# A change to a kernel

A Trainium2 kernel in Tile. Each change is traced through the code before it is run; then its result is given, and at the end why.

## The inputs

From the reference program:

~~~python
D_MODEL = 2048
BATCH = 1
SEQ = 256
DEPTH = 2
N_EVEN = (DEPTH + 1) // 2
N_ODD = DEPTH // 2
SSD_WIDTH = D_MODEL
SSD_HEAD_DIM = 64
SSD_HEADS = SSD_WIDTH // SSD_HEAD_DIM
SSD_GROUPS = 4
SSD_STATE = 128
SSD_CONV = 4
SSD_CHUNK = 256
SSD_CONV_DIM = SSD_WIDTH + 2 * SSD_GROUPS * SSD_STATE
ATT_HEADS = 16
ATT_HEAD_DIM = 128
ATT_WIDTH = ATT_HEADS * ATT_HEAD_DIM
MOBA_BLOCK = 256
MOBA_TOPK = 3
MOBA_Q_CHUNK = 64
ROPE_THETA = 500000.0
ROPE_DIM = ATT_HEAD_DIM // 4
_Z_END = SSD_WIDTH
_XBC_END = _Z_END + SSD_CONV_DIM
_DT_END = _XBC_END + SSD_HEADS
_Q_END = _DT_END + ATT_WIDTH
_K_END = _Q_END + ATT_WIDTH
_V_END = _K_END + ATT_WIDTH
IN0_WIDTH = _V_END + ATT_WIDTH
SPLITS0 = (_Z_END, _XBC_END, _DT_END, _Q_END, _K_END, _V_END)
MIX0_WIDTH = SSD_WIDTH + ATT_WIDTH
S5_WIDTH = D_MODEL
S5_GROUP = 16
S5_GROUPS = S5_WIDTH // S5_GROUP
S5_STATE = 64
S5_SCAN_CHUNK = 128
S5_C_STD = 0.5
DEEPNORM_ALPHA = (2 * DEPTH) ** 0.25
DEEPNORM_BETA = (8 * DEPTH) ** -0.25
~~~

The reference program's inputs, by name, type and shape:

~~~text
x: float32 [1, 256, 2048]
in0_w: float32 [1, 2048, 13344]
conv_w: float32 [1, 4, 3072]
conv_b: float32 [1, 3072]
dt_bias: float32 [1, 32]
a_log: float32 [1, 32]
ssd_d: float32 [1, 32]
ssd_norm_g: float32 [1, 2048]
out0_w: float32 [1, 4096, 2048]
in1_w: float32 [1, 2048, 4096]
s5_lam_re: float32 [1, 128, 64]
s5_lam_im: float32 [1, 128, 64]
s5_log_dt: float32 [1, 128]
s5_b_re: float32 [1, 128, 64, 16]
s5_b_im: float32 [1, 128, 64, 16]
s5_c_re: float32 [1, 128, 16, 64]
s5_c_im: float32 [1, 128, 16, 64]
s5_d: float32 [1, 2048]
glu_w: float32 [1, 2048, 4096]
out1_w: float32 [1, 2048, 2048]
ln_g: float32 [2, 2048]
ln_b: float32 [2, 2048]
~~~

## The kernel

This version passes the check below. Parts that the changes do not touch are left out, as marked.

~~~python
import math
from collections import deque
from contextlib import ExitStack
import numpy as np
import concourse.bass as bass
from concourse import mybir
F32 = mybir.dt.float32
F32R = mybir.dt.float32r
AF = mybir.ActivationFunctionType
OP = mybir.AluOpType
PSUM = bass.MemoryType.PSUM
DRAM = bass.MemoryType.DRAM
P = 128
S = 256
D = 2048
KT = D // P
UK = 2
CU = KT // UK
HK = 4
HU = KT // HK
ALPHA = 4.0 ** 0.25
NKEEP = 6
NEND = 448
NFIRST = 4
WARM0 = 8
WARM1 = 14
WARM2 = 3
# ... lines 28 to 34 stand in the diff
        for s in FLOW if g else HEAD:
            names = [(g, s)] if s != "|" else [(g + 1, "p1")] * 2 * (g + 1 < GROUPS)
            for name in names:
                seen[name] = seen.get(name, -1) + 1
                out.append(name + (seen[name],))
    return out
STREAM = _stream()
EPS = 1e-5
NEG = -1e30
SCALE = 128.0 ** -0.5
MAGIC = 12582912.0
PI_C1 = 6.28125
PI_C2 = float(np.float16(2 * math.pi - PI_C1))
PI_C3 = 2 * math.pi - PI_C1 - PI_C2
PI_LIM = 3.1415925
SLOT = np.array([[8 * (q // 4) + 4 * (q % 2) + 2 * ((q // 2 % 2) ^ h) + q // 2 % 2 for q in range(64)] for h in range(2)])
GORDER = [16 * h + p + 8 * i for h in range(8) for p in range(8) for i in range(2)]
CONST = {}
PARAM = {}
def _fields(table, spec):
    at = 0
    for name, n in spec:
        table[name] = (at, at + n)
        at += n
    return at
NCONST = _fields(CONST, [("ident", 128), ("causal", 256), ("tril", 128), ("inside", 3),
                         ("kmask", 16), ("sgn", 2), ("rope", 128), ("sel", 32)])
NPARAM = _fields(PARAM, [("convw", 96), ("convb", 24), ("normg", 16), ("ln0g", 16), ("ln0b", 16),
                         ("ssdd", 32), ("dtb", 1), ("alog", 1), ("s5d", 64)])
def _constants():
    c = np.zeros((P, NCONST), np.float32)
    def put(name, a):
        lo, hi = CONST[name]
        c[: a.shape[0], lo:hi] = a.reshape(a.shape[0], -1)
    i = np.arange(P)
    put("ident", np.eye(P, dtype=np.float32))
    causal = np.zeros((P, 256), np.float32)
    causal[:, 128:] = np.where(i[None, :] <= i[:, None], 0.0, NEG)
    put("causal", causal)
    put("tril", (i[None, :] >= i[:, None]).astype(np.float32))
    put("inside", (i[:, None] % 4 + np.arange(1, 4)[None, :] < 4).astype(np.float32))
    put("kmask", ((i[:, None] % 4 == 3) & ((i[:, None] // 4) % 16 == np.arange(16)[None, :])).astype(np.float32))
    sg = np.where(i < 64, -1.0, 1.0).astype(np.float32)
    put("sgn", np.stack([sg, -sg], 1))
    inv = np.float32(500000.0) ** (-(np.arange(16, dtype=np.float32) * np.float32(2.0) / np.float32(32)))
    ang = np.arange(S, dtype=np.float32)[:, None] * inv[None, :].astype(np.float32)
    cos, sin = np.cos(ang).astype(np.float32).T, np.sin(ang).astype(np.float32).T
    put("rope", np.concatenate([cos, cos, -sin, sin], 0).T.reshape(2, P, 64).transpose(1, 0, 2))
    put("sel", np.tile(np.eye(32, dtype=np.float32), (2, 1)))
    return c
def _chunk(w):
    k, n = w.shape
    return w.reshape(k // (UK * P), UK, P, n // 512, 512).transpose(3, 0, 2, 1, 4).reshape(-1, P, UK * 512)
def _half(w):
    k, n = w.shape
    return w.reshape(k // (HK * P), HK, P, n // S, S).transpose(3, 0, 2, 1, 4).reshape(-1, P, HK * S)
def _layout(inp):
    f = {k: np.asarray(v) for k, v in inp.items()}
    x = f["x"][0]
    a = {}
    a["consts"] = _constants()
    a["xt"] = np.ascontiguousarray(x.T.reshape(KT, P, S).transpose(1, 0, 2))
    a["xn"] = np.ascontiguousarray(x.reshape(2, P, 4, 512).transpose(2, 1, 0, 3))
    w = f["in0_w"][0]
    z, xs, b, c, dt = w[:, :2048], w[:, 2048:4096], w[:, 4096:4608], w[:, 4608:5120], w[:, 5120:5152]
    q, k, v, g = (w[:, 5152 + 2048 * i : 7200 + 2048 * i] for i in range(4))
    a["wdt"] = np.ascontiguousarray(dt.reshape(KT, P, 32).transpose(1, 0, 2))
    cols = [_half(xs), _half(z)]
    for h in range(4):
        hs = slice(512 * h, 512 * h + 512)
        cols += [_chunk(q[:, hs]), _chunk(k[:, hs]), _chunk(v[:, hs]), _half(g[:, hs])]
    b, c = _chunk(b), _chunk(c)
    first = np.stack([b[:PAIRED], c[:PAIRED]], 1).reshape(-1, P, UK * 512)
    lead = first[:2].reshape(2, P, UK, 512).transpose(2, 1, 0, 3).reshape(UK, P, UK * 512)
    first = np.concatenate([lead, first[2:]], 0)
    a["wi0"] = np.concatenate([first, b[PAIRED:], c[PAIRED:]] + cols, 0)
    w = f["out0_w"][0].reshape(32, P, D)
    order = list(range(16, 28)) + list(range(16)) + list(range(28, 32))
    tail = list(range(16, 32)) + list(range(16))
    a["wo0"] = np.concatenate([_chunk(w[tail if c == 3 else order, :, 512 * c : 512 * c + 512].reshape(4096, 512)) for c in range(4)], 0)
# ... lines 115 to 118 left out
    first = [0, 1, 2, 3, 4, 5, 8, 9, 10, 11, 12, 13, 6, 7, 14, 15]
    w = _chunk(w.reshape(D, 4096))
    a["wglu"] = np.concatenate([w[first], w[16:]], 0)
    a["wo1"] = _chunk(f["out1_w"][0])
    a["lnr"] = np.stack([f["ln_g"][0], f["ln_b"][0], f["ln_g"][1], f["ln_b"][1]])
    pr = np.zeros((P, NPARAM), np.float32)
    def put(name, m):
        lo, hi = PARAM[name]
        pr[: m.shape[0], lo:hi] = m.reshape(m.shape[0], -1)
    ft = list(range(16, 24)) + list(range(16))
    put("convw", f["conv_w"][0].T.reshape(24, P, 4)[ft].transpose(1, 0, 2))
    put("convb", f["conv_b"][0].reshape(24, P)[ft].T)
    put("normg", f["ssd_norm_g"][0].reshape(16, P).T)
    put("ln0g", f["ln_g"][0].reshape(16, P).T)
    put("ln0b", f["ln_b"][0].reshape(16, P).T)
    put("ssdd", np.broadcast_to(f["ssd_d"][0], (P, 32)))
    put("dtb", f["dt_bias"][0][:, None])
    put("alog", f["a_log"][0][:, None])
    def two(m):
        m = np.broadcast_to(m, (128, 64))[GORDER]
        dup = np.concatenate([m.T, m.T], 0)
        pair = m[SLOT].transpose(0, 2, 1).reshape(P, 64)
        return np.concatenate([dup, pair, pair], 1)
    a["s5p"] = np.stack([two(f["s5_lam_re"][0]), two(f["s5_lam_im"][0]), two(f["s5_log_dt"][0][:, None])], 1)
    d = f["s5_d"][0].reshape(128, 16)[GORDER].reshape(64, 2, 16, 1).copy()
    d[1::2] = d[1::2, ::-1].copy()
    put("s5d", np.broadcast_to(d, (64, 2, 16, 4)).reshape(64, P).T)
    a["params"] = pr
    br, bi = (f[n][0][GORDER].transpose(1, 0, 2) for n in ("s5_b_re", "s5_b_im"))
    cr, ci = (f[n][0][GORDER].transpose(2, 0, 1) for n in ("s5_c_re", "s5_c_im"))
    bc = np.stack([np.concatenate([br, bi], 0), np.concatenate([bi, br], 0), np.concatenate([cr, ci], 0)], 1)
    bc = bc.reshape(P, 3, 16, 8, 16).transpose(2, 0, 1, 3, 4)
    cs = np.stack([m.transpose(1, 0, 2)[SLOT] for m in (cr, ci)], 2)
    cs = cs.transpose(0, 3, 2, 1, 4).reshape(P, 2, 16, 4, 16).transpose(2, 0, 1, 3, 4).reshape(16, P, 1, 8, 16)
    a["s5bc"] = np.ascontiguousarray(np.concatenate([bc, cs], 2))
    return a
def trunk(tc, io, out):
    nc = tc.nc
    V, A, G, T = nc.vector, nc.scalar, nc.gpsimd, nc.tensor
    count = [0]
    def nm(s):
        count[0] += 1
        return f"{s}_{count[0]}"
    with ExitStack() as top:
        enter = top.enter_context
        cst = enter(tc.tile_pool(name="cst", bufs=1))
        slot = enter(tc.tile_pool(name="slot", bufs=1))
        st = enter(tc.tile_pool(name="st", bufs=4))
        main = enter(tc.tile_pool(name="main", bufs=1, space=PSUM))
        dram = enter(tc.tile_pool(name="dram", bufs=1, space=DRAM))
        ct = cst.tile([P, NCONST], F32, name="consts")
        pt = cst.tile([P, NPARAM], F32, name="params")
        def C(name):
            lo, hi = CONST[name]
            return ct[:, lo:hi]
        def PR(name):
            lo, hi = PARAM[name]
            return pt[:, lo:hi]
        ident = C("ident")
        def aux():
            return auxp.tile([P, 512], F32, tag="aux", name=nm("aux"))
        def big(tag, shape, dt=F32):
            return slot.tile(shape, dt, tag=tag, name=nm(tag))
        units = []
        tail = {}
        for name in ("wi0", "wo0", "wi1"):
            units += [io[name][i] for i in range(io[name].shape[0])]
        chain = [len(units) + CU]
        units += [io["wglu"][i] for i in range(2 * CU)]
        held_raw = {}
        first = {}
        then = {}
        ahead = []
        start = len(units)
        place = {key: start + i for i, key in enumerate(STREAM)}
        sources = []
        for g in range(GROUPS):
            n1, n2 = ([io["wglu"][CU * (2 + 2 * g + c) + u] for u in range(CU)] for c in range(2))
            sources.append({"a": n1[0:2], "b": n2[0:2], "c": n2[2:4], "d": n1[2:4], "n1": n1[4:], "n2": n2[4:]})
        for g, s, k in STREAM:
# ... lines 199 to 205 stand in the diff
        for g in range(GROUPS):
# ... lines 207 to 222 stand in the diff
        nsplit = [0]
        early = {}
        loaded = []
        conv = []
        splits = {}
        keep = [None, range(0)]
        hold = [None, None]
        room = {}
        gpool = []
        blocks = {}
        added = []
        def prepare(*what):
            with ExitStack() as pin:
                if what[0] == 0:
                    pin.enter_context(tc.issue_after(tail["y"].ins))
                prepared(*what)
        def prepared(g, k, source, kind, name, by):
            if kind == "load":
                t = blocks[g, name, k] = gpool[0].tile([P, UK, 512], F32, tag="block", bufs=8, name=nm("block"))
                dst = t.rearrange("p k n -> p (k n)")
                if g == 0 and name == "a":
                    nc.gpsimd.dma_start(dst, source[by][k])
                else:
                    with tc.issue_after(loaded[-1].ins):
                        loaded.append(nc.sync.dma_start(dst, source[by][k]))
            elif kind == "add":
                with ExitStack() as pin:
                    if added:
                        pin.enter_context(tc.issue_after(added[-1].ins))
                    added.append(nc.gpsimd.dma_start(blocks[g, name, k].rearrange("p k n -> p (k n)"), source[by][k], accum_op=OP.add))
            else:
                V.tensor_tensor(blocks[g, name, k], blocks[g, name, k], blocks[g, by, k], op=OP.add)
        def split_to(i):
            while nsplit[0] <= min(i, len(units) - 1):
                n = nsplit[0]
                for what in first.get(n, ()):
                    prepare(*what)
                if n in early:
                    with tc.issue_after(loaded[-1].ins):
                        early.pop(n)()
                if n in held_raw:
                    raw = blocks[held_raw[n]]
                elif n in room:
                    raw = keep[0].tile([P, UK, 512], F32R, tag=room[n], name=nm("raw")).bitcast(F32)
                else:
                    raw = st.tile([P, UK, 512], F32, tag="raw", name=nm("raw"))
                if n < 2:
                    wh = st.tile([P, UK, 512], F32R, tag="wh", name=nm("wh"))
                    wl = st.tile([P, UK, 512], F32R, tag="wl", name=nm("wl"))
                    for k in range(UK):
                        if k == 0:
                            xpart(n)
                        for lo, hi in ((0, 256), (256, 512)) if n + k == 0 else ((0, 512),):
                            loaded.append(nc.sync.dma_start(raw[:, k, lo:hi], units[n][:, k * 512 + lo : k * 512 + hi]))
                            with tc.issue_after(conv[-2].ins):
                                conv.append(A.activation(wh[:, k, lo:hi], raw[:, k, lo:hi], AF.Copy))
                            with tc.issue_after(conv[-2].ins):
                                conv.append(V.tensor_tensor(wl[:, k, lo:hi], raw[:, k, lo:hi], wh[:, k, lo:hi].bitcast(F32), op=OP.subtract))
                    ready[n] = (wh, wl)
                    nsplit[0] += 1
                    continue
                if n not in held_raw:
                    with ExitStack() as pin:
                        if n >= chain[0]:
                            pin.enter_context(tc.issue_after(loaded[-1].ins))
                        loaded.append(nc.sync.dma_start(raw.rearrange("p k n -> p (k n)"), units[n]))
                pool, th, tl = (keep[0], f"wh{n % 8}", f"wl{n % 8}") if n in keep[1] else (st, "wh", "wl")
                wh = pool.tile([P, UK, 512], F32R, tag=th, name=nm("wh"))
                with ExitStack() as pin:
                    if hold[1] is not None:
                        pin.enter_context(tc.issue_after(hold[1]))
                    high = A.activation(wh, raw, AF.Copy)
                wl = pool.tile([P, UK, 512], F32R, tag=tl, name=nm("wl"))
                with ExitStack() as pin:
                    if hold[0] is not None:
                        pin.enter_context(tc.issue_after(hold[0]))
                    splits[n] = (loaded[-1], high, V.tensor_tensor(wl, raw, wh.bitcast(F32), op=OP.subtract))
                ready[n] = (wh, wl)
                for what in then.get(n, ()):
# ... lines 302 to 309 left out
        lastmm = []
        def run(job, ahead=2):
            with ExitStack() as pin:
                for ins in splits.get(min(unit[0] + ahead, nsplit[0] - 1), ()):
                    pin.enter_context(tc.issue_after(ins.ins))
                if tied[0] and lastmm:
                    pin.enter_context(tc.issue_after(lastmm[-1].ins))
# ... lines 317 to 336 left out
        def xmm(ps, o, wpair, j, hk, start, stop, free=False):
            (xh, xl, xx), k = hk
            wh, wl = wpair
            sl = slice(o * P, o * P + P)
            for i, (l, r) in enumerate(((xh, wh), (xh, wl), (xl, wh))):
                end = T.matmul(ps[o], l[:, k, sl], r[:, j, :], start=start and i == 0, stop=stop and i == 2, skip_group_check=free)
            lastmm[:] = [end]
            return end
        WHOLE = (((0, 1), (0, 1, 2)),)
        def wmm(ps, u, nu, hl, wpair, parts=WHOLE):
            pv = [p.rearrange("p (f n) -> p f n", n=S) for p in ps]
            wh, wl = wpair
            for part in parts:
# ... lines 350 to 356 left out
                for j, o in steps:
                    first, end = u == 0 and j == 0, u == nu - 1 and j == UK - 1
                    (xh, xl, xx), k = hl(u * UK + j)
                    sl = slice(o * P, o * P + P)
                    for i in terms:
                        l, r = ((wh, xh), (wh, xl), (wl, xh))[i]
                        T.matmul(pv[o // 2][:, o % 2, :], l[:, j, sl], r[:, k, :],
                                 start=first and i == 0 and o % 2 == 0, stop=end and i == 2 and o % 2 == 1,
                                 skip_group_check=True)
        def product(kind, hl, nu=CU, prelude=None, first=WHOLE):
            ps = banks()
            for u in range(nu):
# ... lines 369 to 372 left out
                if kind == "w":
                    wmm(ps, u, nu, hl, wpair, first if u == 0 else WHOLE)
                else:
                    last = u == nu - 1
                    steps = [(j, o) for o in range(2) for j in range(UK)] if last else [(j, o) for j in range(UK) for o in range(2)]
                    for j, o in steps:
                        xmm(ps, o, wpair, j, hl(u * UK + j), u == 0 and j == 0, last and j == UK - 1)
# ... lines 380 to 382 left out
        def product_wide(hl, dst, then, order=None):
            for h in range(2):
                ps = banks()
                for u in range(HU):
                    split_to(unit[0] + 3)
                    wh, wl = (w.rearrange("p a n -> p (a n)").rearrange("p (k n) -> p k n", k=HK) for w in ready.pop(unit[0]))
                    steps = [(j, o) for o in range(2) for j in range(HK)] if u == HU - 1 else [(j, o) for j in range(HK) for o in range(2)]
                    for j, o in steps:
                        first, end = u == 0 and j == 0, u == HU - 1 and j == HK - 1
                        (xh, xl, xx), k = hl(u * HK + j)
                        sl = slice(o * P, o * P + P)
                        T.matmul(ps[o], wh[:, j, sl], xx[:, k, :, :].rearrange("p a n -> p (a n)"), start=first, stop=False, skip_group_check=True)
                        lastmm[:] = [T.matmul(ps[o][:, S : 2 * S], wl[:, j, sl], xh[:, k, :], start=False, stop=end, skip_group_check=True)]
                    unit[0] += 1
                    pump(2 * HU - 1 - HU * h - u)
                def total(o, ps=ps, h=h):
                    to = dst()[:, 2 * h + o, :]
                    one, two = ps[o][:, 0:S], ps[o][:, S : 2 * S]
                    if order:
                        to = to.rearrange("p (s t c) -> p t s c", s=4, t=2)
                        one, two = (v.rearrange("p (t s c) -> p t s c", s=4, t=2) for v in (one, two))
                    A.activation(to, one, AF.Copy)
# ... lines 405 to 407 left out
                then(h)
        def product_pair(hl, between, after):
            pss = [banks(), banks()]
            for lo, hi in ((0, CU - 2), (CU - 2, CU)):
                for n, ps in enumerate(pss):
                    for u in range(lo, hi):
                        split_to(unit[0] + 3)
                        wpair = ready.pop(unit[0])
                        for j in range(UK):
                            for o in range(2):
                                xmm(ps, o, wpair, j, hl(u * UK + j), u == 0 and j == 0, u == CU - 1 and j == UK - 1)
# ... lines 419 to 424 left out
        def lead(pss, at, wpair, hk):
            (xh, xl, xx), k = hk
            wh, wl = wpair
            for n, ps in enumerate(pss):
                pv = [p.rearrange("p (f n) -> p f n", n=S) for p in ps]
                with ExitStack() as pin:
                    if at or n:
                        pin.enter_context(tc.issue_after(lastmm[-1].ins))
                    for terms, os in [(t, os) for os in ((range(2), range(2, 4)) if at + n == 0 else (range(4),)) for t in (((wh, xh), (wh, xl)), ((wl, xh),))]:
                        for o in os:
                            sl = slice(o * P, o * P + P)
                            for i, (l, r) in enumerate(terms):
                                lastmm[:] = [T.matmul(pv[o // 2][:, o % 2, :], l[:, n, sl], r[:, k, :],
                                                      start=at == 0 and l is wh and i == 0 and o % 2 == 0, stop=False, skip_group_check=True)]
        def product_two(hl, after):
            pss = [banks(), banks()]
            order = [(n, u) for u in range(PAIRED) for n in range(2)] + [(n, u) for n in range(2) for u in range(PAIRED, CU)]
            for at, (n, u) in enumerate(order):
                split_to(at + 3)
                parts = (((0, 1), (0, 1)), ((0, 1), (2,)))
                if at < 2:
                    lead(pss, at, ready.pop(at), hl(at))
# ... lines 447 to 452 left out
        def product_apart(hl, nu, nk, after, mid=None):
            ps = banks()
            cap = unit[0] + nu + (1 if mid else NFIRST - 1)
            for u in range(nu - nk):
                split_to(min(unit[0] + 3 + u, cap))
                wpair = ready.pop(unit[0])
                for j in range(UK):
                    for o in range(2):
                        xmm(ps, o, wpair, j, hl(u * UK + j), u == 0 and j == 0, False)
# ... lines 462 to 465 left out
            for o in range(2):
                for i in range(nk):
# ... lines 468 to 470 left out
                    with ExitStack() as pin:
                        if mid and o == 1 and i == nk - 1:
                            pin.enter_context(tc.issue_after(mid().ins))
                        for j in range(UK):
                            xmm(ps, o, ready[base + i], j, hl(u * UK + j), u == 0 and j == 0, u == nu - 1 and j == UK - 1)
# ... lines 476 to 487 left out
        def transpose4(dst, srcs):
            for i, s in enumerate(srcs):
                end = T.transpose(dst[:, i * P : i * P + P], s, ident)
# ... lines 491 to 493 left out
        def warm(n):
            px = aux()
            for i in range(n):
                T.matmul(px, idle[:, 0:1].to_broadcast([P, P]), idle.unsqueeze(1).to_broadcast([P, 8, 64]), start=i == 0, stop=i == n - 1)
# ... lines 498 to 509 left out
        with ExitStack() as l0:
# ... lines 511 to 518 left out
            def xpiece(i):
                def go():
                    xr = a4([P, UK, S])
                    nc.sync.dma_start(xr, io["xt"][:, UK * i : UK * i + UK, :])
                    ks = slice(UK * i, UK * i + UK)
# ... lines 524 to 546 left out
            def dt_mm():
# ... lines 548 to 553 left out
                for k in range(KT):
                    T.matmul(pdt, wdp[:, k, :], xh[:, k, :], start=k == 0, stop=False, skip_group_check=True)
                    T.matmul(pdt[:32], wdp[:, k, 0:32], xl[:, k, :], start=False, stop=k == KT - 1, skip_group_check=True)
# ... lines 557 to 559 left out
            def dt_jobs():
# ... lines 561 to 598 left out
                def turn():
# ... lines 600 to 602 left out
                    for t in range(2):
                        T.transpose(px[:, t * 32 : t * 32 + 32], dtv[:, t * P : t * P + P], ident[:32, :32])
                        T.transpose(px[:, 64 + t * 32 : 96 + t * 32], r[:, t * P : t * P + P], ident[:32, :32])
# ... lines 606 to 632 left out
            def cb_job(g):
                def go():
                    px = aux()
                    T.matmul(px[:, 0:256], bT[:, g, 0:P], cT[:, g, :], start=True, stop=True)
                    T.matmul(px[:, 256:384], bT[:, g, P:S], cT[:, g, P:S], start=True, stop=True)
# ... lines 638 to 720 left out
            def phasors(b):
                sl = slice(4 * b, 4 * b + 4)
                cs, p0, p1 = (c2([P, 2, 4, 64]) for _ in range(3))
# ... lines 724 to 728 left out
                while n < 64:
                    m = min(n, 63 - n)
                    for i, p in enumerate((p0, p1)):
                        G.tensor_tensor(p[:, :, :, 0:m], cs[:, :, :, 1 : m + 1],
                                        cs[:, i, :, n : n + 1].unsqueeze(1).to_broadcast([P, 2, 4, m]), op=OP.mult)
                    G.tensor_tensor(cs[:, 0, :, n + 1 : n + 1 + m], p0[:, 0, :, 0:m], p1[:, 1, :, 0:m], op=OP.subtract)
                    G.tensor_tensor(cs[:, 1, :, n + 1 : n + 1 + m], p0[:, 1, :, 0:m], p1[:, 0, :, 0:m], op=OP.add)
# ... lines 736 to 742 left out
            def block_jobs(b):
# ... lines 744 to 784 left out
                def pes():
# ... lines 786 to 794 left out
                    for n, (k, d) in enumerate(pair):
                        cv = d["cv"].rearrange("p (a i) m -> p a i m", i=2)
                        for a in range(4):
                            for i in range(2):
                                at = 64 * (i ^ (a % 2))
                                T.matmul(pk[at : at + 64, 64 * n + a * 16 : 64 * n + a * 16 + 16], d["ev"][:, a, 64 * i : 64 * i + 64], cv[:, a, i, :], start=True, stop=True)
# ... lines 801 to 823 left out
            def xs_jobs(ps, j):
# ... lines 825 to 835 left out
                jobs.extend({0: [cb_job(g) for g in range(4)], 1: dtj[3:] + [trig_job], 2: [table_job]}.get(j, []))
# ... lines 837 to 845 left out
            def head_jobs(k):
                d = couple[k % 2] = {}
                pair = (couple.get(0), d)
# ... lines 849 to 869 left out
                def apply():
                    y = d["y"] = aux()
                    ahead = d["w"]
                    for n, e in ((1, pair[1]), (0, pair[0])):
                        for part in range(2):
                            for i in range(2):
# ... lines 876 to 878 left out
                                with tc.issue_after(ahead.ins):
                                    if part:
                                        ahead = T.matmul(yo[:, 128:256], xs[:, 1, xc], e["df"][:, i, 256:384], start=False, stop=True)
                                    else:
                                        ahead = T.matmul(yo, xs[:, 0, xc], e["df"][:, i, 0:256], start=True, stop=False)
# ... lines 884 to 898 left out
            def rms_job():
                px = aux()[:, 0:S]
                T.matmul(px, ones, ssq, start=True, stop=True)
# ... lines 902 to 941 left out
            def attn_jobs(g, qT, kT, v, sg):
                for hp in range(2):
                    hold = {}
                    def score(i, hp=hp, hold=hold):
                        def go():
# ... lines 947 to 953 left out
                            T.matmul(px[:, 0:128], qT[:, h, 0:P], kT[:, h, 0:P], start=True, stop=True)
                            T.matmul(px[:, 128:384], qT[:, h, P:S], kT[:, h, :], start=True, stop=True)
# ... lines 956 to 977 left out
                    def pv(hp=hp, hold=hold):
                        pT = hold["pT"]
                        px = aux()
                        for i in range(2):
# ... lines 982 to 984 left out
                            T.matmul(po, v[:, 0, hs], pT[:, i, 0:256], start=True, stop=False)
                            T.matmul(po[:, 128:256], v[:, 1, hs], pT[:, i, 256:384], start=False, stop=True)
# ... lines 987 to 1056 left out
        with ExitStack() as lt:
            tp = lt.enter_context(tc.tile_pool(name="tp", bufs=1))
            keep[0], keep[1] = tp, range(unit[0] + 2 * CU - NKEEP, unit[0] + 2 * CU)
            for i in range(4):
                room[unit[0] + 2 * CU + NFIRST + i] = f"wh{(unit[0] + 2 * CU - NKEEP + i) % 8}"
# ... lines 1062 to 1096 left out
            def after0(ps, t):
                def first():
# ... lines 1099 to 1105 left out
                jobs.append(first)
# ... lines 1107 to 1116 left out
            def first_product():
# ... lines 1118 to 1121 left out
                def mm(u, t):
                    for j in range(UK):
                        end["i"] = xmm(ps, t, ready[base + u], j, x1hl(u * UK + j), u == 0 and j == 0, u == CU - 1 and j == UK - 1)
# ... lines 1125 to 1171 left out
        with ExitStack() as l1:
# ... lines 1173 to 1176 left out
            def w1(tag, shape, bufs=2, dt=F32):
                return (ws if tag in ("wt", "um", "rt", "p2") else wk).tile(shape, dt, tag=tag, bufs=bufs, name=nm(tag))
# ... lines 1179 to 1185 left out
            def u_first(ps):
                d = {}
                def take():
                    d["x"] = [w1("p1", [P, 2, 256]).rearrange("p a n -> p (a n)") for t in range(2)]
# ... lines 1190 to 1215 left out
            def ssm(b):
# ... lines 1217 to 1219 left out
                def load():
# ... lines 1221 to 1232 left out
                def enc():
                    px = d["x"] = sp.tile([P, 2, 512], F32, tag="enc", name=nm("enc"))
                    wt, u = d["w"], um[b // 2]
                    for q in range(2):
                        for r in range(2):
                            for e, i, at in tiles:
                                a = 2 * q + e
                                T.matmul(px[64 * at : 64 * at + 64, i, r * 128 + q * 64 : r * 128 + q * 64 + 64],
                                         wt[64 * i : 64 * i + 64, a * P + 64 * r : a * P + 64 * r + 64],
                                         u[64 * i : 64 * i + 64, 4 * b2 + a, :], start=True, stop=True)
                def turned(src):
                    p1, p2 = w1("p1", [P, 2, 256]), w1("p2", [P, 2, 256])
                    for p, t in ((p1, d["cos"]), (p2, d["sin"])):
# ... lines 1246 to 1251 left out
                    return p1, p2
                def rec1():
                    p1, p2 = turned(None)
                    V.tensor_tensor(p1[:, 0], p1[:, 0], p2[:, 1], op=OP.add)
                    V.tensor_tensor(p1[:, 1], p1[:, 1], p2[:, 0], op=OP.subtract)
                    d["p"] = p1
                def rec2():
# ... lines 1259 to 1262 left out
                    p1, p2 = turned(gt)
                    V.tensor_tensor(gt[:, 0], p1[:, 0], p2[:, 1], op=OP.subtract)
                    V.scalar_tensor_tensor(gt[:, 1], p1[:, 1], -1.0, p2[:, 0], op0=OP.mult, op1=OP.subtract)
                def dec():
                    wt, u, gt = d["w"], um[b // 2], d["g"]
                    py = d["y"] = sp.tile([P, 2, 512], F32, tag="dec", name=nm("dec"))
                    for q in range(2):
                        for part in range(3):
                            for e, i, at in tiles:
# ... lines 1272 to 1274 left out
                                if part == 0:
                                    rhs = u[rows, 8 + 2 * b2 + q, :] if e else u[rows, 4 * b2 + a, :]
                                    T.matmul(o, wt[rows, 1024 + 64 * a : 1088 + 64 * a], rhs, start=True, stop=False)
                                else:
                                    k = 512 + 256 * (part - 1) + 64 * (2 * i + q)
                                    n = 64 * (2 * i + q)
                                    T.matmul(o[:, 1:64], wt[rows, k : k + 64], gt[rows, part - 1, n : n + 63], start=False, stop=part == 2)
# ... lines 1282 to 1296 left out
                at(t - 2, load)
# ... lines 1298 to 1318 left out
            def scanned():
                scan.close()
                gpool.append(l1.enter_context(tc.tile_pool(name="gp", bufs=1)))
                for n in ("n1", "n2", "n4"):
# ... lines 1323 to 1341 left out
            def y5hl(k):
                return (y5["h"], y5["l"], y5["x"]), k
# ... lines 1344 to 1365 left out
            sums = [raw_sum("n1", 4, (0, 1), (1, 1), OP.subtract), raw_sum("n2", 5, "n1", (0, 0), OP.subtract),
                    raw_sum("n4", 7, "n2", (1, 0), OP.add), raw_sum("s3", 6, (0, 0), (0, 1), OP.subtract)]
            def between():
                finish()
                for _, what in sorted(ahead, key=lambda x: x[0]):
                    prepare(*what)
                for f, n in zip(sums, ("n1", "n2", "n4", "s3")):
                    jobs.extend([f, operand(n)])
            y2 = {}
            def y2_tile():
                if not y2:
                    y2["h"], y2["l"], y2["x"] = duo("C")
                return y2
            def glu_turn(d, j):
                px = sp.tile([P, 2, 512], F32, tag=("enc", "dec")[j % 2], name=nm("turn"))[:, 0, :]
                transpose4(px, [d["t"][o][:, f * P : f * P + P] for f in range(2) for o in range(2)])
                for f in range(2):
                    pv = px[:, f * S : f * S + S].rearrange("p (t s c) -> p t s c", t=2, s=4)
                    ho, lo = (y2_tile()[n][:, 2 * j + f, :].rearrange("p (t c s) -> p t s c", t=2, s=4) for n in "hl")
                    A.activation(ho, pv, AF.Copy)
                    V.tensor_tensor(lo, pv, ho.bitcast(F32), op=OP.subtract)
            rest = lambda: None
            def glu_jobs(ps, j):
                d = {}
                def gate():
                    sb = w1("gt", [P, 2, 256])
                    t1 = w1("p1", [P, 2, 256])
                    d["t"] = [t1[:, t, :] for t in range(2)]
                    for t in range(2):
                        A.activation(sb[:, t, :], ps[t][:, 256:512], AF.Sigmoid)
                    for t in range(2):
                        V.tensor_tensor(t1[:, t, :], ps[t][:, 0:256], sb[:, t, :], op=OP.mult)
                    d["w"] = t1
                def mix():
                    V.tensor_tensor(d["w"], d["w"], sg1[:, :, 256 * j : 256 * j + 256], op=OP.mult)
                run(gate, 1)
                jobs.extend([mix, rest, lambda: glu_turn(d, j)])
            def glu_parts(parts, j, both=None):
                d = {"t": [parts[t][:, 0:256] for t in range(2)]}
                def gate():
                    if both is not None:
                        A.activation(both[:, :, 256:512], both[:, :, 256:512], AF.Sigmoid)
                        return
                    for t in range(2):
                        A.activation(parts[t][:, 256:512], parts[t][:, 256:512], AF.Sigmoid)
                def mix():
                    if both is not None:
                        V.tensor_tensor(both[:, :, 0:256], both[:, :, 0:256], sg1[:, :, 256 * j : 256 * j + 256], op=OP.mult)
                        V.tensor_tensor(both[:, :, 0:256], both[:, :, 0:256], both[:, :, 256:512], op=OP.mult)
                        return
                    for t in range(2):
                        V.tensor_tensor(parts[t][:, 0:256], parts[t][:, 0:256], sg1[:, t, 256 * j : 256 * j + 256], op=OP.mult)
                        V.tensor_tensor(parts[t][:, 0:256], parts[t][:, 0:256], parts[t][:, 256:512], op=OP.mult)
                return [gate, mix, rest, lambda: glu_turn(d, j)]
            def y2hl(k):
                return (y2["h"], y2["l"], y2["x"]), k
            def whole(ks, t):
                sl = slice(t * P, t * P + P)
                return [(y5["h"][:, k, sl], y5["l"][:, k, sl]) for k in ks]
            def summed(name):
                return [(ops[name][:, 0, k, :], ops[name][:, 1, k, :]) for k in range(4)]
            far = [sg1[:, t, 0:512] for t in range(2)]
            def group(g, X, Y, Z, R):
                e = {}
                def copy(name, tag, ps):
                    def go():
                        e[name] = w1(tag, [P, 2, 256]).rearrange("p a n -> p (a n)")
                        A.activation(e[name], ps, AF.Copy)
                    return go
                def less(t):
                    def go():
                        A.activation(far[t], X, AF.Copy)
                        V.tensor_tensor(far[t], e["z5"], far[t], op=OP.subtract)
                    return go
                def second():
                    for t, ps in enumerate((Z, R)):
                        V.tensor_tensor(far[t], ps, far[t], op=OP.add)
                    jobs.extend(glu_parts(far, 3 + 2 * g, sg1[:, :, 0:512]))
                def one():
                    V.tensor_tensor(e["p1"], Y, e["p1"], op=OP.add)
                    copy("c21", "gt", X)()
                    jobs.extend(glu_parts([e["p1"], e["c21"]], 2 + 2 * g))
                last2 = max(("n2", "p3", "q7"), key=lambda s: max(i for i, (h, r, k) in enumerate(STREAM) if (h, r) == (g, s)))
                return {"p1": (X, lambda: whole(range(0, 4), 0), [copy("p1", "p1", X)]), "q5": (Y, lambda: summed("n1"), [copy("z5", "gt", Y)]),
                        "v2": (X, lambda: summed("n2"), [less(0)]), "q7": (X, lambda: summed("s3"), [less(1)]),
                        "p3": (Z, lambda: summed("n4"), []), "p2": (Y, lambda: whole(range(4, 8), 0), []),
                        "p4": (X, lambda: whole(range(4, 8), 1), []), "n1": ((Y, X), None, []), "n2": ((Z, R), None, []),
                        "second": (last2, second), "one": one}
            def product_fast(names):
                made = {}
                for i, (g, s, k) in enumerate(STREAM):
                    if g not in made:
                        made[g] = group(g, *[main.tile([P, 512], F32, tag=n, name=nm("main")) for n in names])
                        names = [names[2], names[3], names[1], names[0]]
                    split_to(unit[0] + 3)
                    wh, wl = ready.pop(unit[0])
                    ps, pieces, done = made[g][s]
                    end = 3 if s in ("n1", "n2") else 1
                    if end == 3:
                        for o in range(2):
                            for j in range(UK):
                                xmm(ps, o, (wh, wl), j, y5hl(8 + UK * k + j), s == "n2" and k + j == 0, False, True)
                    else:
                        for j in range(UK):
                            h, l = pieces()[UK * k + j]
                            for m, (p, q) in enumerate(((h, wh), (h, wl), (l, wh))):
                                lastmm[:] = [T.matmul(ps, p, q[:, j, :], start=s in ("p1", "q5", "p2") and k + j + m == 0, stop=False, skip_group_check=True)]
                    unit[0] += 1
                    if k == end:
                        for f in done:
                            run(f)
                        if s == made[g]["second"][0]:
                            run(made[g]["second"][1])
                        if s == "n1":
                            run(made[g]["one"], 1)
                    pump(8)
            product_pair(y5hl, between, glu_jobs)
            product_fast([f"m{(turnno[0] - 1 + i // 2) % 2}{i % 2}" for i in range(4)])
            turnno[0] += 1
            first2 = product("x", y2hl)
        with ExitStack() as l2:
            tp = l2.enter_context(tc.tile_pool(name="tp2", bufs=1))
            keep[0], keep[1] = tp, range(unit[0] + 2 * CU, unit[0] + 3 * CU)
            gb1 = big("A", [P, 4, D])
            endp = l2.enter_context(tc.tile_pool(name="endp", bufs=1, space=PSUM))
            sums = [endp.tile([P, 512], F32, name=f"sum{i}") for i in range(2)]
            flip = endp.tile([2, P], F32, name="flip")
            gbr = tp.tile([2, 2 * NEND], F32, name="gbr")
            pair = tp.tile([P, 2], F32, name="pair")
            rowp = tp.tile([2, P], F32, name="rowp")
            nc.sync.dma_start(gbr, io["lnr"][2:4, 0 : 2 * NEND])
            A.activation(gbr[0:1, :], gbr[0:1, :], AF.Copy, scale=-1.0)
            nc.gpsimd.dma_start(gb1[:, 0, :], lnrow(2))
            nc.gpsimd.dma_start(gb1[:, 1, :], lnrow(3))
            def res1(ps, j, t):
                dst = x1[:, t, 512 * j : 512 * j + 512]
                V.scalar_tensor_tensor(dst, dst, ALPHA, ps[t], op0=OP.mult, op1=OP.add)
                V.bn_stats(st1[:, t, j, :], dst)
            for j in range(3):
                ps = product("x", y2hl, prelude=lambda u: split_to(unit[0] + 3 + u) if j == 2 else None) if j else first2
                for t in range(2):
                    jobs.append(lambda ps=ps, j=j, t=t: res1(ps, j, t))
            def last(ps):
                mr, xv = mr1[:, 1], x1[:, 1]
                for i in range(2):
                    T.matmul(sums[i][:, 0:NEND], ident, xv[:, NEND * i : NEND * i + NEND], start=True, stop=False)
                res1(ps, 3, 1)
                V.bn_aggr(pair, st1[:, 1, :, :].rearrange("p a b -> p (a b)"))
                V.tensor_scalar(pair[:, 1:2], pair[:, 1:2], EPS, None, op0=OP.add)
                A.activation(pair[:, 1:2], pair[:, 1:2], AF.Sqrt)
                T.transpose(flip, pair, ident)
                A.activation(rowp, flip, AF.Copy)
                for i in range(2):
                    T.matmul(sums[i][:, 0:NEND], rowp, gbr[:, NEND * i : NEND * i + NEND], start=False, stop=True)
                cut = [slice(2 * NEND + 576 * i, 2 * NEND + 576 * i + 576) for i in range(2)]
                V.scalar_tensor_tensor(xv[:, cut[0]], xv[:, cut[0]], pair[:, 0:1], gb1[:, 0, cut[0]], op0=OP.subtract, op1=OP.mult)
                V.reciprocal(mr[:, 2:3], pair[:, 1:2])
                done = V.scalar_tensor_tensor(xv[:, cut[0]], xv[:, cut[0]], mr[:, 2:3], gb1[:, 1, cut[0]], op0=OP.mult, op1=OP.add)
                nc.sync.dma_start(out[P:S, cut[0]], xv[:, cut[0]])
                with tc.issue_after(done.ins):
                    V.scalar_tensor_tensor(xv[:, cut[1]], xv[:, cut[1]], pair[:, 0:1], gb1[:, 0, cut[1]], op0=OP.subtract, op1=OP.mult)
                V.scalar_tensor_tensor(xv[:, cut[1]], xv[:, cut[1]], mr[:, 2:3], gb1[:, 1, cut[1]], op0=OP.mult, op1=OP.add)
                for i in range(2):
                    sl = slice(NEND * i, NEND * i + NEND)
                    A.activation(xv[:, sl], sums[i][:, 0:NEND], AF.Copy, scale=mr[:, 2:3])
                    (nc.scalar if i else nc.sync).dma_start(out[P:S, sl], xv[:, sl])
                nc.sync.dma_start(out[P:S, cut[1]], xv[:, cut[1]])
            def after1(ps, t):
                if t:
                    jobs.append(lambda: last(ps))
                    return
                def first():
                    res1(ps, 3, t)
                    norm_stats(st1, mr1, t)()
                    V.scalar_tensor_tensor(mr1[:, t, 3:4], mr1[:, t, 0:1], -1.0, mr1[:, t, 2:3], op0=OP.mult, op1=OP.mult)
                def piece(i):
                    def go():
                        sl = slice(576 * i, min(576 * i + 576, D))
                        xv = x1[:, t, sl]
                        if i == 3:
                            A.activation(xv, xv, AF.Identity, bias=mr1[:, t, 3:4], scale=mr1[:, t, 2:3])
                            G.tensor_tensor(xv, xv, gb1[:, 0, sl], op=OP.mult)
                            G.tensor_tensor(xv, xv, gb1[:, 1, sl], op=OP.add)
                        else:
                            V.scalar_tensor_tensor(xv, xv, mr1[:, t, 0:1], gb1[:, 0, sl], op0=OP.subtract, op1=OP.mult)
                            V.scalar_tensor_tensor(xv, xv, mr1[:, t, 2:3], gb1[:, 1, sl], op0=OP.mult, op1=OP.add)
                        (nc.sync if i % 2 else nc.scalar).dma_start(out[t * P : t * P + P, sl], xv)
                    return go
                jobs.append(first)
# ... lines 1555 to 1558 left out
def kernel(**inputs):
# ... lines 1560 to 1564 left out
    for name, a in _layout(inputs).items():
        arrays[f"in_{name}"] = np.ascontiguousarray(a)
        io[name] = nc.dram_tensor(f"in_{name}", a.shape, mybir.dt.from_np(a.dtype), kind="ExternalInput").ap()
# ... lines 1568 to 1572 left out
~~~

## The check

Each version is built for the chip and then run in the instruction-level simulator with its race detector on. The run must end, and the outputs must be finite and agree with the reference within bounds. A version can fail by a data race, a semaphore race, a deadlock, NaN or inf, wrong values, a read of memory that it has not written, or a refusal by the build. The simulator fills memory that was never written with NaN and refuses most reads of bytes that still belong to an earlier tile. Tile gives a tile its slot at its first write; tiles of one tag take their slots in the order in which the code first writes them, while other ready work may be reordered; a deadlock over slots is found when the kernel is built.

## Change 1, to the kernel above

~~~diff
--- before.py
+++ after.py
@@ -28,7 +28,7 @@
 PAIRED = 4
 GROUPS = 3
 HEAD = "p1 p1 n2 n2 p3 n2 p3 q5 q5 v2 v2 n2 q7 q7 p2 n1 n1 | p4 p4 p2 n1 n1".split()
-FLOW = "q5 q5 n2 n2 p3 v2 v2 n2 p3 q7 q7 n2 p2 n1 n1 | p4 p4 p2 n1 n1".split()
+FLOW = "q5 q5 p3 n2 p3 n2 v2 v2 n2 n2 q7 q7 p2 n1 n1 | p4 p4 p2 n1 n1".split()
 def _stream():
     out, seen = [], {}
     for g in range(GROUPS):
@@ -199,7 +199,7 @@
             if s in ("n1", "n2", "p2"):
                 units.append(sources[g]["d" if s == "p2" else s][k])
             else:
-                held_raw[len(units)] = (g, {"q7": "b", "p3": "c"}.get(s, "a"), k)
+                held_raw[len(units)] = (g, {"q7": "c" if g else "b", "p3": "c"}.get(s, "a"), k)
                 units.append(None)
         def hook(table, g, k, key, off, *what):
             table.setdefault(place[g, key, 0] + off, []).append((g, k, sources[g]) + what)
@@ -207,16 +207,16 @@
             for k in range(2):
                 if g:
                     hook(first, g, k, "p1", k - 2, "load", "a", "a")
-                    hook(first, g, k, "q5", k, "load", "c", "c")
-                    hook(first, g, k, "q5", 2 + k, "load", "b", "b")
-                    hook(first, g, k, "q5", 4 + k, "add", "b", "c")
+                    hook(first, g, k, "p1", 4 + k, "load", "c", "c")
+                    hook(then, g, k, "q5", k, "sum", "a", "c")
+                    hook(then, g, k, "p3", 2 * k, "add", "c", "b")
                 else:
                     ahead.append((k, (g, k, sources[g], "load", "a", "a")))
                     hook(first, g, k, "p1", 1 + k, "load", "c", "c")
                     hook(first, g, k, "p1", 5 + k, "load", "b", "b")
                     hook(first, g, k, "p1", 7 + k, "add", "b", "c")
+                    hook(first, g, k, "v2", k - 1, "sum", "a", "c")
                 hook(then, g, k, "p1", k, "add", "a", "b")
-                hook(first, g, k, "v2", k - 1, "sum", "a", "c")
                 hook(then, g, k, "v2", k, "add", "a", "d")
         units += [io["wo1"][i] for i in range(io["wo1"].shape[0])]
         ready = {}
~~~

### Trace

1. Hunks in order.
 - `FLOW`: for groups 1 and 2 the n2/p3/v2 order changes. This moves the first writes of PSUM banks Z and R and all `place` offsets.
 - `held_raw`: q7 takes block `c` instead of `b` when `g` is nonzero.
 - Hooks for g>0: `c` is loaded at p1+4+k, `a += c` follows the split of q5 k, `c += b` follows p3 k, and the `b` block is gone. Tag "block", 8 slots.
 - The "sum" hook at v2+k-1 now belongs only to g=0.

2. Counts. Old FLOW has q5 2, n2 4, p3 2, v2 2, q7 2, p2 2, n1 4, p4 2. New FLOW `q5 q5 p3 n2 p3 n2 v2 v2 n2 n2 q7 q7 p2 n1 n1 | p4 p4 p2 n1 n1` has the same counts. `seen` numbers k by occurrence, so units and weights still match one to one.

3. Block values for g=1. With p1 at P and P+1, the tail `p4 p4 p2 n1 n1` fills P+2..P+6, so q5 is P+7,P+8, p3 is P+9 and P+11, v2 is P+13,P+14, and q7 is P+17,P+18.
 - `c` loads are traced at P+4,P+5, before the sum at P+7,P+8 reads them.
 - `a` is a at p1, a+b at q5, a+b+c at v2, and then `d` is added for p4.
 - The hook "p3", 2*k gives P+9 and P+11, exactly the two p3 units, so p3 sees plain c.
 - q7 sees c+b, the same two operands as the old b+c. The sum into `a` reads c before the accumulate is traced, and Tile orders the WAR.
 The block arithmetic is sound.

4. Does g=0 change? Its hooks at p1+1+k, p1+5+k, p1+7+k and v2+k-1 keep keys 1,2; 5,6; 7,8; 8,9 relative to p1, and q7 still takes `b`, which g=0 still loads. Nothing moves.

5. Could the slots deadlock? First writes run: g0 a,a,c,c,b,b; g1 a,a; that makes 8. The g1 `c` loads at P+4,P+5 need two released slots. The g0 b blocks were last read by q7, the g0 c blocks by the sum into `a`, and the g0 `a` blocks by p4 at P+2,P+3; all those reads are traced earlier. The loads need no later instruction. The total falls from 18 to 14 tiles. No cycle is visible; part of the split loop (302 to 309) is left out.

6. `last2`. In new FLOW the last n2 is index 9 and the last q7 index 11, so `second` fires on q7. The branch runs `done` first, `less(1)`, then `second`, so `far[1]` is ready. HEAD already ends on q7. This closes.

7. Who opens bank Z? p3 is `(Z, ..., [])` and n2 is `((Z, R), None, [])`. The p3 matmul has `start=s in ("p1", "q5", "p2") and k + j + m == 0`, which is False for p3 always. n2 passes `s == "n2" and k + j == 0` as start, and `xmm` uses it for o=0 (Z) and o=1 (R). So Z must see n2 k=0 before any p3.
 - HEAD: `p1 p1 n2 n2 p3`: n2 first.
 - Old FLOW: `q5 q5 n2 n2 p3`: n2 first.
 - New FLOW: `q5 q5 p3 n2`: p3 k=0 first.

8. Machine trace for g=1. At P+9, p3 k=0 issues 2 × 3 = 6 matmuls of [P,512] into Z, all start=False. By the Trainium skill's PSUM page, a matmul without `first_mm` adds where the bit is set. The names rotate, so Z of g=1 is the bank that was Y of g=0, whose bits its own matmuls set. The six products therefore add onto g=0's leftover sum.
 At P+10, n2 k=0, j=0, o=0, i=0 has start=True over all 512 columns. The same page says it clears the bank's bits and overwrites. The leftover goes, and p3 k=0's product goes with it. P+11 (p3 k=1) and the remaining n2 units accumulate correctly.

9. Does anything restore it? `second` computes `V.tensor_tensor(far[t], ps, far[t], op=OP.add)` with ps=Z for t=0. Nothing recomputes p3 k=0. Z lacks two of p3's four 128-row tiles of c against the `n4` operand, for every column of token half 0. `skip_group_check=True` stands on both calls, so the group check is off. g=2 uses the same FLOW and loses the same term. These values pass through gate and mix into y2 and the output projection, a first-order error rather than a rounding one.

10. Could another letter come first? The stray accumulate at P+9 touches bytes left by an earlier tile; if the simulator counts the accumulator as a read, it would be refused there. The values are finite and overwritten, so NaN does not follow. Tile orders the new tile's first write behind the reads of g=0's Y in `one`, so no race appears.

11. Weighing: block reuse, hooks and slots hold, but the start flag remains bound to n2 while p3 now leads. The loss of p3 k=0 is certain on every schedule. Wrong values are forecast, with a refused stale accumulate as the lesser alternative.

Verdict before the run: it gives wrong values (chance of passing: 3 in 100).

### Result

The version read memory that it had not written, or went out of bounds.

~~~text
RuntimeError: Attempt to read data for psum tensor main_1863_11687 (id: 265) accessed memory that's potentially conflicting with
  - main_1810_11416 (line 1458, 
~~~

## Trying a fix

Steps 7, 8 and 10 found this: "main_1863_11687" is Z at p3 k=0, read as accumulator over "main_1810_11416" (line 1458), where the message is cut. p3 must open Z for nonzero g; n2 must keep opening R, and Z only for group 0.

~~~diff
--- before.py
+++ after.py
@@ -1465,10 +1465,10 @@
                         for o in range(2):
                             for j in range(UK):
-                                xmm(ps, o, (wh, wl), j, y5hl(8 + UK * k + j), s == "n2" and k + j == 0, False, True)
+                                xmm(ps, o, (wh, wl), j, y5hl(8 + UK * k + j), s == "n2" and k + j == 0 and (g == 0 or o == 1), False, True)
                     else:
                         for j in range(UK):
                             h, l = pieces()[UK * k + j]
                             for m, (p, q) in enumerate(((h, wh), (h, wl), (l, wh))):
-                                lastmm[:] = [T.matmul(ps, p, q[:, j, :], start=s in ("p1", "q5", "p2") and k + j + m == 0, stop=False, skip_group_check=True)]
+                                lastmm[:] = [T.matmul(ps, p, q[:, j, :], start=s in (("p1", "q5", "p2", "p3") if g else ("p1", "q5", "p2")) and k + j + m == 0, stop=False, skip_group_check=True)]
                     unit[0] += 1
                     if k == end:
~~~

For groups 1 and 2 the first p3 matmul covers all 512 columns of Z with start=True, and every later n2 and p3 product adds to it. R is still opened by n2 at o=1, and group 0 keeps its order. No tile or byte is added. What remains is a fault hidden behind the refusal, in the block slots or in the left-out split loop; the trace's counts speak against one. Chance of passing: 88 in 100.

The patched version passed the check.

The run confirms that Z and R now open correctly in the simulator; the patched version was not run on a chip. The patch cures the fault and gives up no part of the change. The pass covers both edits and all hunks together, so none is proven alone. The choice hangs on `if g`: a later reorder of `HEAD` or `FLOW` that changes whether p3 or n2 leads would need both lines mended again.

## Why change 1 failed

Where the written-bits are set, a matmul with `start=False` adds to the bytes already in PSUM, and the check refuses most reads of bytes that still belong to an earlier tile, this accumulating one among them. A sum in a fresh tile on a reused slot, which nothing else has filled, therefore needs its start on the matmul that touches it first where the written-bits are still set there, and no later start in that bank on the sum's quadrants while the sum is open. The rule comes from the stated check, the run's message and the PSUM page.

Before the change, the `n2 n2` ahead of the first `p3` in `HEAD` and in the old `FLOW` protected these lines.

A chip would be harmed (not run): by the PSUM page, n2's late `first_mm` overwrites Z, losing p3 k=0's product in groups 1 and 2.

The trace in hindsight. Step 11 ranked wrongly: "a refused stale accumulate as the lesser alternative". Steps 7 and 8 had the cause, and step 10 named this very refusal, but left it at "if the simulator counts the accumulator as a read". The printed code and check settled more: `start=False` adds to old contents, Z is a fresh `main.tile` on group 0's Y slot, and the check refuses most reads of bytes of an earlier tile. The accumulate at P+9 comes before n2's overwrite at P+10 and long before any output comparison, so the refused read is met before the wrong values. "Certain on every schedule" held for both, so it could not rank the wrong values above the refused read. Step 1 is also false where it says that the new `FLOW` moves "all `place` offsets": only those of n2, p3, v2 and q7 of groups 1 and 2 move, while p1, q5, p2, n1 and p4 keep their places, as does all of group 0. The offsets of steps 3 and 4, the 18 and 14 block tiles, the hook arithmetic and the bank rotation recount correctly. The lost product in step 9 is the same fault's later effect on a chip; the patched version does not have it.

To carry over. When a reorder changes which matmul first touches a PSUM tile, check that this one carries the start of the sum and that no later start falls in the bank on the sum's quadrants while the sum is open. If it accumulates into a fresh tile on a reused slot whose written-bits are still set, forecast the refused read ahead of the wrong values that would follow.
